# A change to a kernel

A Trainium2 kernel in Tile. Each change is traced through the code before it is run; then its result is given, and at the end why.

## The reference

~~~python
import jax, jax.numpy as jnp
from jax import lax
import numpy as np
D_MODEL = 1024
BATCH = 1
SEQ = 1024
DEPTH = 1
D_MIX = D_MODEL
HEAD_DIM = 64
ATTN_WIDTH = D_MIX // 2
CONV_WIDTH = D_MIX - ATTN_WIDTH
N_HEADS = ATTN_WIDTH // HEAD_DIM
N_KV_HEADS = 2
GQA_GROUP = N_HEADS // N_KV_HEADS
KV_WIDTH = N_KV_HEADS * HEAD_DIM
N_CONV_GROUPS = CONV_WIDTH // HEAD_DIM
WINDOW = 128
CONV_K = 3
IN_WIDTH = ATTN_WIDTH + 2 * KV_WIDTH + 3 * CONV_WIDTH
N_KEYS = 128
N_EXPERTS = N_KEYS * N_KEYS
PEER_HEADS = 8
PEER_TOPK = 16
D_KEY = 256
D_HALF = D_KEY // 2
PEER_CHUNK = 128
EPS = 1e-6
NEG = -1e30
kernel_name = "hybrid_swa_sink_shortconv_peer_adaln"
def rms_norm(x, g):
    x32 = x.astype(jnp.float32)
    y = x32 * lax.rsqrt(jnp.mean(x32 * x32, axis=-1, keepdims=True) + EPS)
    return (y * g.astype(jnp.float32)).astype(x.dtype)
def head_rms_norm(x, g, n_groups):
    shp = x.shape
    xh = x.reshape(shp[:-1] + (n_groups, HEAD_DIM))
    y = rms_norm(xh, g.reshape(n_groups, HEAD_DIM))
    return y.reshape(shp)
def modulate(h, shift, scale):
    return h * (1 + scale[:, None, :]) + shift[:, None, :]
def sliding_window_sink_attention(q, k, v, sinks):
    bsz, s_len = q.shape[0], q.shape[1]
    nb = s_len // WINDOW
    qb = q.reshape(bsz, nb, WINDOW, N_KV_HEADS, GQA_GROUP, HEAD_DIM)
    kb = k.reshape(bsz, nb, WINDOW, N_KV_HEADS, HEAD_DIM)
    vb = v.reshape(bsz, nb, WINDOW, N_KV_HEADS, HEAD_DIM)
    def with_prev(t):
        prev = jnp.pad(t[:, :-1], ((0, 0), (1, 0), (0, 0), (0, 0), (0, 0)))
        return jnp.concatenate([prev, t], axis=2)
    kk, vv = with_prev(kb), with_prev(vb)
    s = jnp.einsum('bnqkgd,bnjkd->bnkgqj', qb, kk).astype(jnp.float32) * (HEAD_DIM ** -0.5)
    qi = jnp.arange(WINDOW)[:, None]
    kj = jnp.arange(2 * WINDOW)[None, :]
    diff = qi + WINDOW - kj
    rel_ok = (diff >= 0) & (diff < WINDOW)
    blk = jnp.arange(nb)[:, None, None]
    valid = rel_ok[None] & ((blk > 0) | (kj[None] >= WINDOW))
    s = jnp.where(valid[None, :, None, None], s, NEG)
    sink = sinks.astype(jnp.float32).reshape(N_KV_HEADS, GQA_GROUP)[None, None, :, :, None, None]
    m = jnp.maximum(jnp.max(s, axis=-1, keepdims=True), sink)
    e = jnp.exp(s - m)
    p = e / (jnp.sum(e, axis=-1, keepdims=True) + jnp.exp(sink - m))
    o = jnp.einsum('bnkgqj,bnjkd->bnqkgd', p.astype(v.dtype), vv)
    return o.reshape(bsz, s_len, ATTN_WIDTH)
def short_gated_conv(b_gate, c_gate, u, conv_w):
    z = c_gate * u
    zp = jnp.pad(z, ((0, 0), (CONV_K - 1, 0), (0, 0)))
    s_len = z.shape[1]
    conv = zp[:, 0:s_len] * conv_w[0] + zp[:, 1:s_len + 1] * conv_w[1] + zp[:, 2:s_len + 2] * conv_w[2]
    return b_gate * conv
def peer_layer(h, w_query, peer_keys1, peer_keys2, peer_u, peer_v):
    bsz, s_len, d = h.shape
    t = bsz * s_len
    hf = h.reshape(t, d)
    q = (hf @ w_query).reshape(t, PEER_HEADS, D_KEY)
    s1 = jnp.einsum('thd,hnd->thn', q[..., :D_HALF], peer_keys1).astype(jnp.float32)
    s2 = jnp.einsum('thd,hnd->thn', q[..., D_HALF:], peer_keys2).astype(jnp.float32)
    v1, i1 = lax.top_k(s1, PEER_TOPK)
    v2, i2 = lax.top_k(s2, PEER_TOPK)
    cand = (v1[..., :, None] + v2[..., None, :]).reshape(t, PEER_HEADS, PEER_TOPK * PEER_TOPK)
    sc, ci = lax.top_k(cand, PEER_TOPK)
    e1 = jnp.take_along_axis(i1, ci // PEER_TOPK, axis=-1)
    e2 = jnp.take_along_axis(i2, ci % PEER_TOPK, axis=-1)
    idx = e1 * N_KEYS + e2
    gates = jax.nn.softmax(sc, axis=-1).astype(h.dtype)
    nchunk = t // PEER_CHUNK
    hc = hf.reshape(nchunk, PEER_CHUNK, d)
    ic = idx.reshape(nchunk, PEER_CHUNK, PEER_HEADS, PEER_TOPK)
    gc = gates.reshape(nchunk, PEER_CHUNK, PEER_HEADS, PEER_TOPK)
    def chunk_fn(args):
        hx, ix, gx = args
        u = peer_u[ix]
        a = jax.nn.gelu(jnp.einsum('td,thkd->thk', hx, u), approximate=False)
        vsel = peer_v[ix]
        return jnp.einsum('thk,thkd->td', gx * a, vsel)
    out = lax.map(chunk_fn, (hc, ic, gc))
    return out.reshape(bsz, s_len, d)
def setup_inputs(seed: int = 0) -> dict:
    key = jax.random.key(seed)
    ks = jax.random.split(key, 20)
    D = D_MODEL
    f32 = jnp.float32
    return {
        "x": jax.random.normal(ks[0], (BATCH, SEQ, D), f32),
        "c": jax.random.normal(ks[1], (BATCH, D), f32),
        "w_ada": jax.random.normal(ks[2], (D, 6 * D), f32) * D ** -0.5,
        "b_ada": jax.random.normal(ks[3], (6 * D,), f32) * 0.02,
        "norm1_g": 1.0 + 0.02 * jax.random.normal(ks[4], (D,), f32),
        "w_in": jax.random.normal(ks[5], (D, IN_WIDTH), f32) * D ** -0.5,
        "b_in": jax.random.normal(ks[6], (IN_WIDTH,), f32) * 0.02,
        "attn_sinks": jax.random.normal(ks[7], (N_HEADS,), f32) * 0.5,
        "conv_w": jax.random.normal(ks[8], (CONV_K, CONV_WIDTH), f32) * CONV_K ** -0.5,
        "attn_out_g": 1.0 + 0.02 * jax.random.normal(ks[9], (ATTN_WIDTH,), f32),
        "conv_out_g": 1.0 + 0.02 * jax.random.normal(ks[10], (CONV_WIDTH,), f32),
        "w_out": jax.random.normal(ks[11], (D_MIX, D), f32) * D_MIX ** -0.5,
        "b_out": jax.random.normal(ks[12], (D,), f32) * 0.02,
        "norm2_g": 1.0 + 0.02 * jax.random.normal(ks[13], (D,), f32),
        "w_query": jax.random.normal(ks[14], (D, PEER_HEADS * D_KEY), f32) * D ** -0.5,
        "peer_keys1": jax.random.normal(ks[15], (PEER_HEADS, N_KEYS, D_HALF), f32) * D_HALF ** -0.5,
        "peer_keys2": jax.random.normal(ks[16], (PEER_HEADS, N_KEYS, D_HALF), f32) * D_HALF ** -0.5,
        "peer_u": jax.random.normal(ks[17], (N_EXPERTS, D), f32) * D ** -0.5,
        "peer_v": jax.random.normal(ks[18], (N_EXPERTS, D), f32) * PEER_HEADS ** -0.5,
        "final_g": 1.0 + 0.02 * jax.random.normal(ks[19], (D,), f32),
    }
def reference(x, c, w_ada, b_ada, norm1_g, w_in, b_in, attn_sinks, conv_w, attn_out_g,
              conv_out_g, w_out, b_out, norm2_g, w_query, peer_keys1, peer_keys2,
              peer_u, peer_v, final_g):
    bsz, s_len, _ = x.shape
    for _layer in range(DEPTH):
        ada = jax.nn.silu(c) @ w_ada + b_ada
        shift1, scale1, gate1, shift2, scale2, gate2 = jnp.split(ada, 6, axis=-1)
        h = modulate(rms_norm(x, norm1_g), shift1, scale1)
        proj = h @ w_in + b_in
        o1 = ATTN_WIDTH
        o2 = o1 + KV_WIDTH
        o3 = o2 + KV_WIDTH
        o4 = o3 + CONV_WIDTH
        o5 = o4 + CONV_WIDTH
        q = proj[..., :o1].reshape(bsz, s_len, N_HEADS, HEAD_DIM)
        k = proj[..., o1:o2].reshape(bsz, s_len, N_KV_HEADS, HEAD_DIM)
        v = proj[..., o2:o3].reshape(bsz, s_len, N_KV_HEADS, HEAD_DIM)
        b_gate = proj[..., o3:o4]
        c_gate = proj[..., o4:o5]
        u_conv = proj[..., o5:]
        attn = head_rms_norm(sliding_window_sink_attention(q, k, v, attn_sinks), attn_out_g, N_HEADS)
        conv = head_rms_norm(short_gated_conv(b_gate, c_gate, u_conv, conv_w), conv_out_g, N_CONV_GROUPS)
        mix = jnp.concatenate([attn, conv], axis=-1) @ w_out + b_out
        x = x + gate1[:, None, :] * mix
        h2 = modulate(rms_norm(x, norm2_g), shift2, scale2)
        x = x + gate2[:, None, :] * peer_layer(h2, w_query, peer_keys1, peer_keys2, peer_u, peer_v)
    return rms_norm(x, final_g)
_drawn_inputs = setup_inputs
def setup_inputs(seed=0):
    import zlib
    import numpy as np
    out = dict(_drawn_inputs(seed))
    spreads = {}
    factors = {'norm1_g': 2.99,
     'b_in': 2.671,
     'attn_sinks': 173.701,
     'attn_out_g': 14.636,
     'conv_out_g': 14.258,
     'b_out': 10.459,
     'norm2_g': 10.682,
     'final_g': 21.519}
    for name, (base, spread) in spreads.items():
        noise = np.random.default_rng([zlib.crc32(name.encode()), seed]).standard_normal(out[name].shape)
        drawn = base * np.exp(spread * noise) if base else spread * noise
        out[name] = __import__('jax').numpy.asarray(drawn.astype(out[name].dtype))
    for name, factor in factors.items():
        out[name] = (out[name] * factor).astype(out[name].dtype)
    return out
~~~

## The kernel

This version passes the check below. Parts that the changes do not touch are left out, as marked.

~~~python
# ... lines 1 to 5 stand in the diff
from concourse.masks import make_identity
from concourse._compat import with_exitstack
F32 = mybir.dt.float32
F32R = mybir.dt.float32r
BF16 = mybir.dt.bfloat16
I32 = mybir.dt.int32
U32 = mybir.dt.uint32
AF = mybir.ActivationFunctionType
ALU = mybir.AluOpType
PSUM = bass.MemoryType.PSUM
P = 128
T = 1024
D = 1024
NT = T // P
NC = D // P
NK = 128
# ... lines 22 to 24 left out
SPARSE = [2, 6, 7]
DENSE = [0, 1, 3, 4, 5]
DENSE_CH = [(0, 3), (3, 2)]
GROUPS = [[0, 1, 2], [3, 4, 5], [6, 7]]
ND = len(DENSE)
WD = ND * P
TG = 32
NTG = WD // TG
CB = 4
# ... lines 34 to 41 left out
V_BIN = 48
# ... lines 43 to 50 left out
class Beside:
    def __init__(self, gen):
        self.gen, self.due, self.done = gen, 0.0, 0
    def run(self, cost, rate):
        self.due += cost * rate
        while self.due >= 1.0 and self.gen is not None:
            self.due -= 1.0
            self.done += 1
            if next(self.gen, None) is None:
                self.gen = None
    def rest(self):
        while self.gen is not None:
            self.run(1.0, 1.0)
# ... lines 64 to 82 left out
):
    nc = tc.nc
    cst = ctx.enter_context(tc.tile_pool(name="cst", bufs=1))
    dr = ctx.enter_context(tc.tile_pool(name="dr", bufs=1, space=bass.MemoryType.DRAM))
    ident = cst.tile([P, P], F32, name="ident")
# ... lines 88 to 96 left out
    sc = cst.tile([P, NC], F32, name="sc")
    nc.scalar.activation(sc, vec[:, V_C : V_C + NC], AF.Silu)
    acol = cst.tile([P, 48], F32, name="acol")
    A1 = cst.tile([P, NC], F32, name="A1")
    A2 = cst.tile([P, NC], F32, name="A2")
    gb = cst.tile([P, NC], F32, name="gb")
    zc = cst.tile([P, 4, 2], F32, name="zc")
    nc.vector.memset(zc, 0.0)
    hDH = cst.tile([P, NC, WD], F32R, name="hDH")
    hDL = cst.tile([P, NC, WD], F32R, name="hDL")
    x1_d = [dr.tile([P, D], F32, name=f"x1d{i}") for i in range(NT)]
    h2_d = {i: dr.tile([P, D], F32, name=f"h2d{i}") for i in SPARSE}
    a2_d = dr.tile([1, D], F32, name="a2_d")
    g2_d = dr.tile([1, D], F32, name="g2_d")
    s2_d = dr.tile([1, D], F32, name="s2_d")
    G_d = dr.tile([NTG, P, NK * TG], F32, name="G_d")
    idx = {}
    gates = {}
    def rms_rstd(srcs, dst, junk_pool, name):
        n = len(srcs)
        ss = cst.tile([P, n], F32, tag="ss", name=f"ss_{name}", bufs=2)
        for i, s in enumerate(srcs):
            junk = junk_pool.tile([P, D], BF16, tag="junk", name=f"junk_{name}{i}")
            nc.scalar.activation(junk, s, AF.Square, accum_out=ss[:, i : i + 1])
        rt = cst.tile([P, n], F32, tag="rt", name=f"rt_{name}", bufs=2)
        nc.scalar.activation(rt, ss, AF.Sqrt, scale=1.0 / D, bias=eps)
        nc.vector.reciprocal(dst, rt)
    def top16(vals, v, ix):
        nc.vector.max(v[:, 0:8], vals)
        nc.vector.max_index(ix[:, 0:8], v[:, 0:8], vals)
        nc.vector.match_replace(vals, v[:, 0:8], vals, LOW)
        nc.vector.max(v[:, 8:16], vals)
# ... lines 129 to 136 stand in the diff
        ps_t = pctx.enter_context(tc.tile_pool(name="ps_t", bufs=4, space=PSUM, reuse_waits="tile"))
        def bank(which, name):
            return (ps_a if which == "a" else ps_t).tile([P, 512], F32, tag="b", name=name)
        NS = 1 + max(len(g) for g in GROUPS)
        kT = fs.tile([P, NS * P], F32, name="kT")
        vt = fs.tile([P, NS, P], F32, name="vt")
        mask = fs.tile([P, 2 * P], F32, name="mask")
# ... lines 144 to 156 left out
        for i in range(7):
            pt = bank("t", f"selT_ps{i}")
            nc.tensor.transpose(pt[:14, :P], sel[:, i, :], ident)
            nc.vector.tensor_copy(selT[:, i, :], pt[:14, :P])
        iotaA = sl_.tile([P, 16, 64], BF16, name="iotaA")
# ... lines 162 to 164 left out
        class Weights:
            def __init__(self, key):
                self.src = [(w_in, k) for k in range(18)] + [(w_out, k) for k in range(NC)]
                self.src += [(w_query, k) for k in range(16)]
                self.key, self.at, self.ready = key, 0, []
# ... lines 170 to 192 left out
        class Front:
            def __init__(self, tiles, chunks, hH, hL, key):
                self.tiles, self.hH, self.hL, self.fp, self.key = tiles, hH, hL, None, key
                self.n = len(tiles)
                self.W = self.n * P
                self.chunks = [(a * P, n * P, a, n) for a, n in chunks]
                self.weights = Weights(key)
                self.cost = sum(24 * (w / 2350.0 + 0.014) for _, w, _, _ in self.chunks)
            def tmp(self, name):
                return self.fp.tile([P, self.W + 2], F32, tag="t", name=name, bufs=5)
            def sq(self, name):
                return self.fp.tile([P, 512], F32, tag="s", name=name, bufs=4)
            def big(self, name):
                return self.fp.tile([P, 8 * self.W], F32, tag="big", name=name, bufs=2)
            def lin(self, name):
                parts = self.weights.take()
                res = []
                for o, w, a, n in self.chunks:
                    ps = bank("a", f"lin_{self.key}{name}_{a}")
                    k = 0
                    for q, (H, L) in enumerate(parts):
                        for wt, h in ((H, self.hH), (H, self.hL), (L, self.hH)):
                            for c in range(NC // 2):
                                nc.tensor.matmul(
                                    ps[:, :w], wt[:, c, :], h[:, q * (NC // 2) + c, o : o + w],
                                    start=(k == 0), stop=(k == 3 * NC - 1),
                                )
# ... lines 220 to 260 stand in the diff
            def att_scores(self, j, qo):
                i = self.tiles[j]
                q0 = j * P
                lo = 0 if i > 0 else P
                wd = 2 * P - lo
                k0 = j * P if i > 0 else P
                def small(tag):
                    return cst.tile([P, 8], F32, tag=tag, name=f"{tag}{i}", bufs=2)
                mx = small("mx")
                S = []
                for m2 in range(2):
                    for kv in range(2):
                        ps = bank("t", f"S{i}_{m2}{kv}")
                        pr = slice(64 * kv, 64 * kv + 64)
                        for jj in range(2):
                            nc.tensor.matmul(
                                ps[:, jj * 256 : jj * 256 + wd],
# ... lines 278 to 283 left out
                        for jj in range(2):
                            h = 4 * kv + 2 * m2 + jj
                            nc.vector.tensor_tensor_reduce(
                                s[:, jj, lo:],
                                ps[:, jj * 256 : jj * 256 + wd],
# ... lines 289 to 291 left out
                                ALU.add,
# ... lines 293 to 316 left out
            def att_out(self, j, qo, S):
# ... lines 318 to 320 left out
                for kv in range(2):
                    for half in halves:
                        pt = bank("t", f"pT{i}_{kv}{half}")
# ... lines 324 to 340 left out
            def head_norm(self, mixr, m0, m1):
                key, n, W, nm = self.key, self.n, self.W, m1 - m0
                if nm > 1:
                    sq = self.big(f"sq{key}{m0}")[:, : nm * W]
                else:
                    sq = self.tmp(f"sq{key}{m0}")[:, :W]
                sq = sq.rearrange("p (m t) -> p m t", m=nm)
                ps = bank("a", f"hss{key}{m0}")
                for j in range(n):
                    tk = slice(j * P, (j + 1) * P)
                    nc.scalar.activation(sq[:, :, tk], mixr[:, m0:m1, tk], AF.Square)
                    for m in range(nm):
                        nc.tensor.matmul(
                            ps[:, j * 16 : j * 16 + 2 * nm], sq[:, m, tk], sel[:, m, : 2 * nm],
                            start=(m == 0), stop=(m == nm - 1),
                        )
                hc = fp_small(f"hc{key}{m0}")
                src = ps[:, : n * 16].rearrange("p (j h) -> p j h", h=16)[:, :, : 2 * nm]
                hv = hc[:, : n * 16].rearrange("p (j h) -> p j h", h=16)[:, :, : 2 * nm]
                nc.scalar.activation(hv, src, AF.Sqrt, scale=1.0 / 64, bias=eps)
                nc.vector.reciprocal(hv, hv)
                pt = bank("t", f"hT{key}{m0}")
                for j in range(n):
                    nc.tensor.transpose(
                        pt[: 2 * nm, j * P : (j + 1) * P], hc[:, j * 16 : j * 16 + 2 * nm], ident
                    )
                hr = self.fp.tile([16, W], F32, tag="hr", name=f"hr{key}{m0}")
                nc.scalar.copy(hr[: 2 * nm, :], pt[: 2 * nm, :W])
                for m in range(nm):
                    pb = bank("t", f"hb{key}_{m0 + m}")
                    nc.tensor.matmul(pb[:, :W], selT[: 2 * nm, m, :], hr[: 2 * nm, :], start=True, stop=True)
                    nc.vector.scalar_tensor_tensor(
# ... lines 373 to 379 stand in the diff
                    next(pre)
                    next(pre)
                    modulate1()
# ... lines 383 to 391 stand in the diff
                    nc.vector.tensor_copy(kT[:, :P], kT[:, prev * P : (prev + 1) * P])
                    nc.vector.tensor_copy(vt[:, 0, :], vt[:, prev, :])
                for blk in range(6):
                    bias = vec[:, V_BIN + blk : V_BIN + blk + 1]
                    if blk == B_K + 1:
                        vT = self.tmp(f"vT{key}")
                    res = self.lin(f"in{blk}")
                    yield "p", 0.9 * self.cost
                    for sl, ps, a, nn in res:
                        if blk < 4:
                            nc.scalar.activation(mixr[:, blk, sl], ps, AF.Identity, bias=bias)
                        elif blk == B_K:
                            o = P + sl.start
                            nc.scalar.activation(kT[:, o : o + nn * P], ps, AF.Identity, bias=bias)
                        else:
                            nc.scalar.activation(vT[:, sl], ps, AF.Identity, bias=bias)
                            pt = bank("t", f"vt{key}{a}")
                            for i in range(nn):
                                nc.tensor.transpose(
                                    pt[:, i * P : (i + 1) * P], vT[:, (a + i) * P : (a + i + 1) * P], ident
                                )
                            nc.scalar.copy(
                                vt[:, 1 + a : 1 + a + nn, :].rearrange("p a b -> p (a b)"), pt[:, : nn * P]
                            )
                    yield "p", 0.1 * self.cost
                pend = None
                nxt = 0
                for cb in range(4):
                    for kind in range(3):
                        blk = 6 + 3 * cb + kind
                        at = 3 * cb + kind
# ... lines 423 to 427 left out
                        bias = vec[:, V_BIN + blk : V_BIN + blk + 1]
# ... lines 429 to 460 left out
                while extra:
                    extra.pop(0)()
                self.head_norm(mixr, 7, 8)
                for m in range(8):
                    self.put(m, mixr[:, m, :])
                yield "p", 3.0
                x1 = self.load_x("x1")
                ss8 = cst.tile([P, n, NC], F32, tag="ss8", name=f"ss8_{key}")
                for m in range(NC):
                    o = self.tmp(f"os{key}_{m}")
                    res = self.lin(f"o{m}")
                    yield "p", 0.9 * self.cost
                    for sl, ps, a, nn in res:
                        nc.scalar.activation(
                            o[:, sl], ps, AF.Identity, scale=acol[:, 16 + m : 17 + m], bias=gb[:, m : m + 1]
                        )
                        pt = bank("t", f"oT{key}_{m}_{a}")
                        for i in range(nn):
                            nc.tensor.transpose(
                                pt[:, i * P : (i + 1) * P], o[:, (a + i) * P : (a + i + 1) * P], ident
                            )
                        xs = x1[:, a : a + nn, m * P : (m + 1) * P]
                        nc.vector.tensor_tensor(
                            xs, xs, pt[:, : nn * P].rearrange("p (a b) -> p a b", b=P), op=ALU.add
                        )
                        for i in range(n):
                            junk = gs.tile([P, D], BF16, tag="junk", name=f"junk2{key}_{m}_{i}")
                            nc.scalar.activation(
                                junk[:, :P], xs[:, i, :], AF.Square, accum_out=ss8[:, i, m : m + 1]
                            )
                    yield "p", 0.1 * self.cost
                rstd2 = cst.tile([P, n], F32, tag="rstd2", name=f"rstd2_{key}")
                ss2 = cst.tile([P, n], F32, tag="ss2", name=f"ss2_{key}")
                nc.vector.tensor_reduce(ss2, ss8, axis=mybir.AxisListType.X, op=ALU.add)
                nc.scalar.activation(ss2, ss2, AF.Sqrt, scale=1.0 / D, bias=eps)
# ... lines 496 to 501 stand in the diff
                if gathered:
                    bc = self.big(f"bc{key}")
                    nc.sync.dma_start(bc[:, 0:D], a2_d[0].partition_broadcast(P))
                    nc.sync.dma_start(bc[:, D : 2 * D], s2_d[0].partition_broadcast(P))
                    for j, i in gathered:
                        nc.vector.tensor_tensor(x1[:, j, :], x1[:, j, :], bc[:, 0:D], op=ALU.mult)
                        nc.vector.tensor_tensor(x1[:, j, :], x1[:, j, :], bc[:, D : 2 * D], op=ALU.add)
# ... lines 509 to 523 stand in the diff
                        pk = bank("t", f"pk{key}_{hs}_{a}")
                        for i in range(nn):
                            nc.tensor.matmul(
                                pk[:, i * P : (i + 1) * P],
                                qq[:, (a + i) * P : (a + i + 1) * P],
                                ky,
                                start=True,
                                stop=True,
                            )
                        nc.scalar.copy(S[:, sl], pk[:, : nn * P])
                    h, s = hs // 2, hs % 2
                    for j, i in enumerate(self.tiles):
                        if hs == 0:
                            tb[i] = sl_.tile([P, 2, 16, 8], BF16, tag="tb", name=f"tb{i}", bufs=ND)
                        if s == 0:
                            tvs[j] = sl_.tile([P, 2, 16], F32, tag=f"tv{j}", name=f"tv{i}_{h}", bufs=2)
                        ti = sl_.tile([P, 16], U32, tag="ti", name=f"ti{i}_{hs}", bufs=4)
                        top16(S[:, j * P : (j + 1) * P], tvs[j][:, s, :], ti)
                        nc.gpsimd.tensor_copy(tb[i][:, s, :, h], ti)
# ... lines 543 to 550 stand in the diff
                scv[i] = sl_.tile([P, 8, 16], F32, tag="scv", name=f"scv{i}", bufs=ND)
# ... lines 552 to 565 stand in the diff
            if i in SPARSE:
                gt = cst.tile([P, P], F32, tag="gates", name=f"gates{i}", bufs=len(SPARSE))
            else:
                gt = sl_.tile([P, P], F32, tag="gatesd", name=f"gates{i}")
            g3 = gt.rearrange("p (k h) -> p h k", h=8)
            nc.vector.tensor_tensor(g3, sc_, sc_[:, :, 0:1].to_broadcast([P, 8, 16]), op=ALU.subtract)
            nc.scalar.activation(gt, gt, AF.Exp)
            gsu = sl_.tile([P, 8], F32, tag="gs", name=f"gs{i}")
            nc.vector.tensor_reduce(gsu, g3, axis=mybir.AxisListType.X, op=ALU.add)
            nc.vector.reciprocal(gsu, gsu)
            gk = gt.rearrange("p (k h) -> p k h", h=8)
            nc.vector.tensor_tensor(gk, gk, gsu.unsqueeze(1).to_broadcast([P, 16, 8]), op=ALU.mult)
            gates[i] = gt
            cu = sl_.tile([P, P], U32, tag="cu", name=f"cu{i}")
            nc.vector.tensor_copy(cu.rearrange("p (k h) -> p k h", h=8), ci[i].rearrange("p h k -> p k h"))
            t0 = sl_.tile([P, P], U32, tag="t0", name=f"t0_{i}")
            nc.vector.tensor_scalar(t0, cu, 56.0, None, op0=ALU.add)
            nc.vector.tensor_scalar(t0, t0, 3, None, op0=ALU.logical_shift_right)
            fa = sl_.tile([P, P], F32, tag="fa", name=f"fa{i}")
            nc.vector.tensor_scalar(fa, t0, 8.0, 0.0, op0=ALU.subtract, op1=ALU.max)
            t1 = sl_.tile([P, P], F32, tag="t1", name=f"t1_{i}")
            nc.vector.tensor_scalar(t1, cu, 72.0, 0.0, op0=ALU.subtract, op1=ALU.max)
            ca = sl_.tile([P, P], BF16, tag="ca", name=f"ca{i}")
            nc.vector.tensor_tensor(ca, fa, t1, op=ALU.add)
# ... lines 590 to 593 left out
            cb = sl_.tile([P, P], BF16, tag="cb", name=f"cb{i}")
            nc.vector.tensor_tensor(cb, fa, t1, op=ALU.add)
            ef = []
            for s, cc in ((0, ca), (1, cb)):
                e = sl_.tile([P, P], F32, tag=f"e{s}", name=f"e{i}{s}")
                for q in range(2):
                    sl = slice(64 * q, 64 * q + 64)
# ... lines 601 to 627 left out
        def ada_col(n, acc):
            pt = bank("t", f"ada_c{n}")
# ... lines 630 to 639 left out
        def modulate1(fp):
            for n in range(4):
                ada_col(n, ada_acc(fp, n))
            nc.vector.scalar_tensor_tensor(
                A1, acol[:, 8:16], 1.0, vec[:, V_N1 : V_N1 + NC], op0=ALU.add, op1=ALU.mult
            )
        def ada_rest(fp, n):
            acc = ada_acc(fp, n)
            hs = slice((n % 2) * 512, (n % 2) * 512 + 512)
# ... lines 649 to 671 left out
        def dense_gates(gg, tiles):
            for i in tiles:
                yield from dense_gates1(gg, i)
        def dense_gates1(gg, i):
            e1, e2 = select(i)
            yield 10.0
            pt = bank("t", f"eT{i}")
# ... lines 679 to 685 left out
            for tg in range(P // TG):
                stg = gg.tile([P, NK, TG], F32, tag="stg", name=f"stg{i}_{tg}", bufs=2)
                for q in range(TG // 4):
# ... lines 689 to 713 left out
                    ps = bank("t", f"G{i}_{t0}")
# ... lines 715 to 730 left out
        def finish(i, acc):
            g2 = row(f"g2{i}")
            nc.sync.dma_start(g2, g2_d[0].partition_broadcast(P))
            xr = row(f"xr{i}")
            nc.sync.dma_start(xr, x1_d[i])
            yield
            yield
            nc.vector.tensor_tensor(acc, acc, g2, op=ALU.mult)
            yield
            nc.vector.tensor_tensor(acc, acc, xr, op=ALU.add)
            fg = row(f"fg{i}")
            nc.sync.dma_start(fg, final_g.partition_broadcast(P))
            yield
            ss = cst.tile([P, 1], F32, tag="ssf", name=f"ssf{i}", bufs=2)
            junk = gs.tile([P, D], BF16, tag="junk", name=f"junkf{i}")
            nc.scalar.activation(junk, acc, AF.Square, accum_out=ss)
            nc.scalar.activation(ss, ss, AF.Sqrt, scale=1.0 / D, bias=eps)
            yield
            yield
            r = cst.tile([P, 1], F32, tag="rf", name=f"rf{i}", bufs=2)
            nc.vector.reciprocal(r, ss)
            nc.vector.scalar_tensor_tensor(fg, acc, r, fg, op0=ALU.mult, op1=ALU.mult)
            yield
            nc.sync.dma_start(out[i * P : (i + 1) * P, :], fg)
        def choose(i):
            e1, e2 = select(i)
            ix = cst.tile([P, P], I32, tag="idx", name=f"idx{i}", bufs=len(SPARSE))
            nc.vector.scalar_tensor_tensor(ix, e1, 128.0, e2, op0=ALU.mult, op1=ALU.add)
            idx[i] = ix
        def sparse_experts():
            CH = 8
            nch = P // CH
            order, at = [], {}
            after = dict(zip(SPARSE, SPARSE[1:]))
            for i in SPARSE:
# ... lines 766 to 771 left out
                for c in range(nch):
                    last = order.index((i, "u", c * CH + CH - 1))
# ... lines 774 to 777 left out
            rows, hs, h2, acc, av, wv = [], {}, {}, {}, {}, {}
            fin = []
            def do(what, i, c):
                sl = slice(c * CH, c * CH + CH)
# ... lines 782 to 791 left out
            def gather(n):
# ... lines 793 to 807 left out
            for n, (i, which, j) in enumerate(order):
                while sent < n + len(rows_in):
                    gather(sent)
# ... lines 811 to 819 left out
                elif j == 0:
                    acc[i] = ps_g.tile([P, D], F32, tag="acc", name=f"acc{i}")
                    nc.vector.tensor_scalar(acc[i], t, wv[i][:, 0:1], None, op0=ALU.mult)
                else:
                    nc.vector.scalar_tensor_tensor(
                        acc[i], t, wv[i][:, j : j + 1], acc[i], op0=ALU.mult, op1=ALU.add
# ... lines 826 to 828 left out
                if which == "v" and j == P - 1:
                    fin.append(finish(i, acc[i]))
                elif fin and next(fin[0], 1) == 1:
                    fin.pop(0)
                yield 1.0
            for _ in fin[0]:
                yield 1.0
        def front(q, hH, hL):
            return Front(GROUPS[q], [(0, len(GROUPS[q]))], hH, hL, f"g{q}")
        fronts = [
# ... lines 839 to 885 stand in the diff
        Vr = {}
        Wp = {}
        Vp = {}
        Gt = {}
        def load_G(k, q):
            if q == 0:
                Gt[k] = dp.tile([P, NTG, CB * TG], F32, tag="G", name=f"Gb{k}", bufs=2)
            n = NTG // CB
            nc.sync.dma_start(
                Gt[k][:, q * n : (q + 1) * n, :],
                G_d.rearrange("g p f -> p g f")[:, q * n : (q + 1) * n, k * CB * TG : (k + 1) * CB * TG],
            )
        def fetch_U(b):
            raw = dp.tile([P, NC, P], F32, tag="U", name=f"U{b}", bufs=2)
            nc.sync.dma_start(raw.rearrange("p c j -> p (c j)"), peer_uT[b])
            Ur[b] = raw
        def split_U(b, part):
            if part == 0:
                H = dp.tile([P, NC, P], F32R, tag="UH", name=f"UH{b}", bufs=2)
                nc.scalar.copy(H, Ur[b])
                Up[b] = [H]
            else:
                L = dp.tile([P, NC, P], F32R, tag="UL", name=f"UL{b}", bufs=2)
                nc.gpsimd.tensor_tensor(L, Ur.pop(b), Up[b][0].bitcast(F32), op=ALU.subtract)
                Up[b].append(L)
        def fetch_V(b, hf):
            raw = dp.tile([P, 512], F32, tag="V", name=f"V{b}_{hf}", bufs=VRAW)
            nc.sync.dma_start(raw, peer_v[b * P : (b + 1) * P, hf * 512 : hf * 512 + 512])
            Vr[b, hf] = raw
        def split_V(v, part):
            b, hf = v
            if part == 0:
                H = dp.tile([P, 512], F32R, tag="VH", name=f"VH{b}_{hf}", bufs=2 * CB)
# ... lines 919 to 924 left out
        def A(b):
            UH, UL = Up.pop(b)
            w = dp.tile([P, WD], F32, tag="W", name=f"W{b}", bufs=2)
            for a, n in DENSE_CH:
                sl = slice(a * P, (a + n) * P)
                ps = ps_d.tile([P, 512], F32, tag="a", name=f"A{b}_{a}")
                k = 0
                for u, h in ((UH, hDH), (UH, hDL), (UL, hDH)):
                    for c in range(NC):
                        nc.tensor.matmul(
                            ps[:, : n * P], u[:, c, :], h[:, c, sl], start=(k == 0), stop=(k == 3 * NC - 1)
                        )
                        k += 1
                nc.scalar.activation(w[:, sl], ps[:, : n * P], AF.Gelu)
                yield n * 24 * (P / 2350.0 + 0.005)
            def weigh():
                g = Gt[b // CB][:, :, (b % CB) * TG : (b % CB + 1) * TG]
                w3 = w.rearrange("p (g t) -> p g t", t=TG)
                nc.vector.tensor_tensor(w3, w3, g, op=ALU.mult)
            def high():
                H = dp.tile([P, WD], F32R, tag="WH", name=f"WH{b}", bufs=CB + 1)
                nc.scalar.copy(H, w)
                Wp[b] = [H]
            def low():
                L = dp.tile([P, WD], F32R, tag="WL", name=f"WL{b}", bufs=CB + 1)
                nc.vector.tensor_tensor(L, w, Wp[b][0].bitcast(F32), op=ALU.subtract)
                Wp[b].append(L)
            posts.extend([weigh, high, low])
        def V(k, hf, t):
            hs = slice(hf * 512, hf * 512 + 512)
            ts_ = slice(t * P, (t + 1) * P)
            ps = ps_v.tile([P, 512], F32, tag="v", name=f"V{k}_{hf}_{t}")
            n = 0
            for b in range(k * CB, (k + 1) * CB):
                WH, WL = Wp[b]
                VH, VL = Vp[b, hf]
                for w, v in ((WH, VH), (WH, VL), (WL, VH)):
                    nc.tensor.matmul(ps, w[:, ts_], v, start=(n == 0), stop=(n == 3 * CB - 1))
# ... lines 963 to 971 stand in the diff
        for k in range(nk):
            if k + 1 < nk:
                seq.append(("A", (k + 1) * CB))
            if k + 1 < nk:
                seq += [("V", k, hf, t) for hf in range(2) for t in range(ND)]
            else:
                seq += [("V", k, hf, t) for t in range(ND) for hf in range(2)]
            if k + 1 < nk:
                seq += [("A", b) for b in range((k + 1) * CB + 1, (k + 2) * CB)]
        todo = [(b, hf) for hf in range(2) for b in range(CB)]
        ahead = iter([(b, hf) for k in range(nk) for hf in range(2) for b in range(k * CB, (k + 1) * CB)])
        posts, fins = [], []
        def fetch_next():
            v = next(ahead, None)
            if v is not None:
# ... lines 987 to 991 left out
        for _ in range(VRAW):
# ... lines 993 to 995 left out
        for u in seq:
            isA = u[0] == "A"
# ... lines 998 to 1000 left out
            if isA:
# ... lines 1002 to 1004 left out
                if b + 1 < NK:
# ... lines 1006 to 1012 left out
                for q, cost in enumerate(A(b)):
                    if q == 0:
                        if b + 1 < NK:
                            split_U(b + 1, 1)
                        if b + 2 < NK:
# ... lines 1018 to 1024 left out
                    yield cost
            else:
                _, k, hf, t = u
                last = (k + 1) * CB - 1
                if last not in Wp:
# ... lines 1030 to 1033 left out
                V(k, hf, t)
                for p in old[:2]:
                    p()
                yield 1.3
                for p in old[2:]:
                    p()
                for v in vs:
                    split_V(v, 1)
                    fetch_next()
                for f in fins[:]:
# ... lines 1044 to 1064 stand in the diff
    a = {k: np.asarray(v) for k, v in inp.items()}
    def cols(v):
        return v.reshape(-1, P).T
    heads = np.arange(512).reshape(2, 4, 64).transpose(1, 0, 2).reshape(-1)
    mixp = np.concatenate([heads, 512 + np.arange(512)])
    order = [np.arange(512)[heads], np.arange(512, 768)]
    for cb in range(4):
        for base in (1280, 1792, 768):
            order.append(base + P * cb + np.arange(P))
    inp_ = np.concatenate(order)
    def blocks(w):
        return w.reshape(NC, P, -1, P).transpose(2, 1, 0, 3).reshape(-1, P, NC * P)
# ... lines 1077 to 1092 left out
    return {
        "x": a["x"][0],
        "vecs": vecs,
        "w_ada": a["w_ada"].reshape(NC, P, 12, 512).transpose(2, 1, 0, 3),
# ... lines 1097 to 1108 left out
def kernel(**inputs):
# ... lines 1110 to 1115 left out
    for name, v in _layout(inputs).items():
        v = np.ascontiguousarray(v)
        arrays[f"in_{name}_dram"] = v
        args.append(
            nc.dram_tensor(f"in_{name}_dram", v.shape, mybir.dt.from_np(v.dtype), kind="ExternalInput").ap()
        )
    args.append(nc.dram_tensor("out_0_dram", (T, D), F32, kind="ExternalOutput").ap())
# ... lines 1123 to 1126 left out
~~~

## The check

Each version is built for the chip and then run in the instruction-level simulator with its race detector on. The run must end, and the outputs must be finite and agree with the reference within bounds. A version can fail by a data race, a semaphore race, a deadlock, NaN or inf, wrong values, a read of memory that it has not written, or a refusal by the build. The simulator fills memory that was never written with NaN and refuses most reads of bytes that still belong to an earlier tile. Tile gives a tile its slot at its first write; tiles of one tag take their slots in the order in which the code first writes them, while other ready work may be reordered; a deadlock over slots is found when the kernel is built.

## Change 1, to the kernel above

~~~diff
--- before.py
+++ after.py
@@ -1,5 +1,4 @@
 from contextlib import ExitStack
-from itertools import chain
 import concourse.bass as bass
 import concourse.tile as tile
 from concourse import mybir
@@ -129,8 +128,9 @@
         nc.vector.max_index(ix[:, 8:16], v[:, 8:16], vals)
     gp = ctx.enter_context(tc.tile_pool(name="gp", bufs=ROWS[0]))
     gs = ctx.enter_context(tc.tile_pool(name="gs", bufs=1))
+    slx = ExitStack()
     with ExitStack() as fctx:
-        sl_ = fctx.enter_context(tc.tile_pool(name="sl", bufs=1))
+        sl_ = slx.enter_context(tc.tile_pool(name="sl", bufs=1, side="right"))
         fs = fctx.enter_context(tc.tile_pool(name="fs", bufs=1))
         pctx = ExitStack()
         ps_a = pctx.enter_context(tc.tile_pool(name="ps_a", bufs=4, space=PSUM, reuse_waits="tile"))
@@ -220,41 +220,54 @@
                                 k += 1
                     res.append((slice(o, o + w), ps[:, :w], a, n))
                 return res
-            def put(self, c, hf, o=0):
+            def put(self, c, hf, o=0, beside=False):
                 sl = slice(o, o + hf.shape[1])
-                if c % 2:
+                if c % 2 or beside:
                     nc.scalar.copy(self.hH[:, c, sl], hf)
                 else:
                     nc.vector.tensor_copy(self.hH[:, c, sl], hf)
-                nc.vector.tensor_tensor(self.hL[:, c, sl], hf, self.hH[:, c, sl].bitcast(F32), op=ALU.subtract)
-            def norm_T(self, xb, rstd, A, sh, name, by=None, parts=None):
-                by = by or self
+                sub = nc.gpsimd if beside else nc.vector
+                sub.tensor_tensor(self.hL[:, c, sl], hf, self.hH[:, c, sl].bitcast(F32), op=ALU.subtract)
+            def norm_T(self, xb, rstd, A, sh, name, by=None, a=0, n=None, hT=None):
+                beside = by is not None
+                by, n = by or self, n or self.n
+                for c in range(NC):
+                    if hT is None:
+                        hf = by.tmp(f"hf_{self.key}{name}_{c}_{a}")[:, : n * P]
+                    else:
+                        hf = hT[:, c, :]
+                    pt = bank("t", f"nT_{self.key}{name}_{c}_{a}")
+                    for i in range(n):
+                        nc.tensor.transpose(pt[:, i * P : (i + 1) * P], xb[:, a + i, c * P : (c + 1) * P], ident)
+                    nc.scalar.activation(
+                        hf, pt[:, : n * P], AF.Identity, scale=A[:, c : c + 1], bias=sh[:, c : c + 1]
+                    )
+                    if hT is None:
+                        self.put(c, hf, a * P, beside)
+                    yield
+            def rows_norm(self, xb, rstd):
                 for i in range(self.n):
                     nc.scalar.activation(xb[:, i, :], xb[:, i, :], AF.Copy, scale=rstd[:, i : i + 1])
-                for a, n in parts or [(0, self.n)]:
-                    for c in range(NC):
-                        hf = by.tmp(f"hf_{self.key}{name}_{c}_{a}")[:, : n * P]
-                        pt = bank("t", f"nT_{self.key}{name}_{c}_{a}")
-                        for i in range(n):
-                            nc.tensor.transpose(
-                                pt[:, i * P : (i + 1) * P], xb[:, a + i, c * P : (c + 1) * P], ident
-                            )
-                        nc.scalar.activation(
-                            hf, pt[:, : n * P], AF.Identity, scale=A[:, c : c + 1], bias=sh[:, c : c + 1]
-                        )
-                        self.put(c, hf, a * P)
-                        yield
-            def first_norm(self, by=None, parts=None):
-                by = by or self
-                xb = by.load_x(f"xa{self.key}", self)
+            def first_norm(self, by=None, xb=None, hT=None):
+                xb = (by or self).load_x(f"xa{self.key}", self, xb)
                 yield
                 rstd1 = cst.tile([P, self.n], F32, tag=f"rstd1_{self.n}", name=f"rstd1_{self.key}", bufs=2)
                 rms_rstd([xb[:, i, :] for i in range(self.n)], rstd1, gs, f"n1_{self.key}")
                 yield
-                yield from self.norm_T(xb, rstd1, A1, acol[:, 0:8], "a", by, parts)
-            def load_x(self, name, of=None):
+                self.rows_norm(xb, rstd1)
+                yield
+                self.hT = hT
+                m = 0 if hT is None else hT.shape[2] // P
+                for a, n, h in ((0, m, hT), (m, self.n - m, None)):
+                    if n:
+                        yield from self.norm_T(xb, rstd1, A1, acol[:, 0:8], "a", by, a, n, h)
+            def put_all(self):
+                for c in range(NC):
+                    self.put(c, self.hT[:, c, :])
+            def load_x(self, name, of=None, xb=None):
                 of = of or self
-                xb = self.big(f"{name}{self.key}")[:, : 8 * of.W].rearrange("p (a d) -> p a d", d=D)
+                if xb is None:
+                    xb = self.big(f"{name}{self.key}")[:, : 8 * of.W].rearrange("p (a d) -> p a d", d=D)
                 for j, i in enumerate(of.tiles):
                     nc.sync.dma_start(xb[:, j, :], x[i * P : (i + 1) * P, :])
                 return xb
@@ -373,7 +386,7 @@
                         mixr[:, m0 + m, :], mixr[:, m0 + m, :], vec[:, V_MG + m0 + m : V_MG + m0 + m + 1], pb[:, :W],
                         op0=ALU.mult, op1=ALU.mult,
                     )
-            def run(self, prev=0, extra=None, modulate1=None, after=None, first=False):
+            def run(self, prev=0, extra=None, modulate1=None, after=None):
                 key, fp, W, n = self.key, self.fp, self.W, self.n
                 if modulate1 is not None:
                     pre = self.first_norm()
@@ -383,9 +396,6 @@
                     for _ in pre:
                         pass
                     yield "p", 3.0
-                elif first:
-                    for _ in self.first_norm():
-                        yield "p", 2.0
                 mixr = self.big(f"mixr{key}").rearrange("p (m t) -> p m t", m=8)
                 qo = mixr[:, 0:4, :]
                 if prev:
@@ -496,6 +506,7 @@
                 nc.vector.reciprocal(rstd2, ss2)
                 for j, i in enumerate(self.tiles):
                     nc.sync.dma_start(x1_d[i], x1[:, j, :])
+                self.rows_norm(x1, rstd2)
                 for _ in self.norm_T(x1, rstd2, A2, acol[:, 24:32], "b"):
                     pass
                 gathered = [(j, i) for j, i in enumerate(self.tiles) if i in SPARSE]
@@ -509,15 +520,18 @@
                         nc.sync.dma_start(h2_d[i], x1[:, j, :])
                 yield "p", 3.0
                 tvs = {}
-                pre = after.first_norm(self, [(1, after.n - 1), (0, 1)]) if after is not None else iter(())
+                pre = after() if after is not None else iter(())
                 for hs in range(16):
-                    if 3 <= hs < 5 + NC:
+                    for _ in range(0 if hs < 2 or hs == 15 else 2 if hs >= 9 else 1):
                         next(pre, None)
                     ky = fs.tile([P, P], F32, tag="key", name=f"key{key}_{hs}", bufs=2)
                     nc.sync.dma_start(ky, keysT[hs])
                     qq = self.tmp(f"qqs{key}_{hs}")
                     S = self.tmp(f"Sk{key}_{hs}")
                     res = self.lin(f"q{hs}")
+                    if hs == 15:
+                        for _ in pre:
+                            pass
                     yield "q", 0.9 * self.cost
                     for sl, ps, a, nn in res:
                         nc.scalar.copy(qq[:, sl], ps)
@@ -543,8 +557,6 @@
                         if s == 1:
                             pairs_head(i, h, tvs[j])
                     yield "q", 0.1 * self.cost
-                for _ in pre:
-                    pass
         scv, ci, tb = {}, {}, {}
         def pairs_head(i, h, tv):
             if h == 0:
@@ -552,14 +564,14 @@
                 ci[i] = sl_.tile([P, 8, 16], U32, tag="ci", name=f"ci{i}", bufs=ND)
             cand = sl_.tile([P, 80], F32, tag="cand", name=f"cand{i}_{h}", bufs=2)
             v1, v2 = tv[:, 0, :], tv[:, 1, :]
-            nc.vector.tensor_scalar(cand[:, 0:16], v2, v1[:, 0:1], None, op0=ALU.add)
-            nc.vector.tensor_tensor(
+            nc.gpsimd.tensor_tensor(cand[:, 0:16], v2, v1[:, 0:1].to_broadcast([P, 16]), op=ALU.add)
+            nc.gpsimd.tensor_tensor(
                 cand[:, 16:72].rearrange("p (a b) -> p a b", b=8),
                 v1[:, 1:8].unsqueeze(2).to_broadcast([P, 7, 8]),
                 v2[:, 0:8].unsqueeze(1).to_broadcast([P, 7, 8]),
                 op=ALU.add,
             )
-            nc.vector.tensor_scalar(cand[:, 72:80], v1[:, 8:16], v2[:, 0:1], None, op0=ALU.add)
+            nc.gpsimd.tensor_tensor(cand[:, 72:80], v1[:, 8:16], v2[:, 0:1].to_broadcast([P, 8]), op=ALU.add)
             top16(cand, scv[i][:, h, :], ci[i][:, h, :])
         def select(i):
             sc_ = scv[i]
@@ -839,47 +851,61 @@
             front(0, hDH[:, :, 0 : 3 * P], hDL[:, :, 0 : 3 * P]),
             front(1, hDH[:, :, 2 * P :], hDL[:, :, 2 * P :]),
         ]
+        def norm_ahead(fr, by, xb, hT):
+            yield from fr.first_norm(by, xb, hT)
+            if xb is None:
+                fr.put_all()
         with tc.tile_pool(name="f0", bufs=1) as f0:
             rest = [lambda n=n: ada_rest(f0, n) for n in range(4, 12)]
             fronts[0].fp = f0
-            for _ in fronts[0].run(extra=rest, modulate1=lambda: modulate1(f0), after=fronts[1]):
+            hT = f0.tile([P, NC, P], F32, name="hT0")
+            for _ in fronts[0].run(
+                extra=rest,
+                modulate1=lambda: modulate1(f0),
+                after=lambda: norm_ahead(fronts[1], fronts[0], None, hT),
+            ):
                 pass
         pctx.close()
         ps_g = ctx.enter_context(tc.tile_pool(name="ps_g", bufs=1, space=PSUM, reuse_waits="tile"))
         pctx = ExitStack()
         ps_a = pctx.enter_context(tc.tile_pool(name="ps_a2", bufs=2, space=PSUM, reuse_waits="tile"))
         ps_t = pctx.enter_context(tc.tile_pool(name="ps_t2", bufs=2, space=PSUM, reuse_waits="tile"))
-        gg = fctx.enter_context(tc.tile_pool(name="gg", bufs=1, reuse_waits="tile"))
+        gg = fctx.enter_context(tc.tile_pool(name="gg", bufs=1, reuse_waits="tile", side="right"))
         iota4 = gg.tile([P, NK, 4], BF16, name="iota4")
         nc.gpsimd.iota(
             iota4, pattern=[[1, NK], [0, 4]], base=0, channel_multiplier=0, allow_small_or_imprecise_dtypes=True
         )
         gather = Beside(sparse_experts())
         gates_of = Beside(dense_gates(gg, [0, 1]))
+        last = Front(GROUPS[2], [(0, 2)], None, None, "g2")
+        def ahead_of_last():
+            gates_of.rest()
+            st = gg.tile([P, NK, TG], F32, tag="stg", name="stg_x", bufs=2).rearrange("p a b -> p (a b)")
+            xb = st[:, 0 : 2 * D].rearrange("p (a d) -> p a d", d=D)
+            return norm_ahead(last, fronts[1], xb, st[:, 2 * D : 4 * D].rearrange("p (c t) -> p c t", c=NC))
         with tc.tile_pool(name="f1", bufs=1, reuse_waits="tile") as f1:
             fronts[1].fp = f1
-            for kind, cost in fronts[1].run(prev=3):
+            for kind, cost in fronts[1].run(prev=3, after=ahead_of_last):
                 gates_of.run(cost, RATE_G[kind, 1])
                 gather.run(cost, RATE_F[kind, 1])
-        gates_of = Beside(chain(gates_of.gen or (), dense_gates(gg, [3, 4, 5])))
+        gates_of = Beside(dense_gates(gg, [3, 4, 5]))
         with tc.tile_pool(name="f2", bufs=1, reuse_waits="tile") as f2:
-            hSH = f2.tile([P, NC, 2 * P], F32R, name="hSH")
-            hSL = f2.tile([P, NC, 2 * P], F32R, name="hSL")
-            fr = front(2, hSH, hSL)
-            fr.fp = f2
-            for kind, cost in fr.run(prev=3, first=True):
+            last.hH = f2.tile([P, NC, 2 * P], F32R, name="hSH")
+            last.hL = f2.tile([P, NC, 2 * P], F32R, name="hSL")
+            last.fp = f2
+            last.put_all()
+            for kind, cost in last.run(prev=3):
                 gates_of.run(cost, RATE_G[kind, 2])
                 gather.run(cost, RATE_F[kind, 2])
         print("gates left", gates_of.gen is not None, gates_of.done, "E", gather.done)
         gates_of.rest()
         choose(6)
-        choose(7)
         pctx.close()
     dp = ctx.enter_context(tc.tile_pool(name="dp", bufs=1, reuse_waits="tile"))
     ps_d = ctx.enter_context(tc.tile_pool(name="ps_d", bufs=2, space=PSUM, reuse_waits="tile"))
     ps_v = ctx.enter_context(tc.tile_pool(name="ps_v", bufs=2, space=PSUM, reuse_waits="tile"))
     rows_in += [dp] * (ROWS[1] - ROWS[0])
-    acc_d = dp.tile([P, ND, D], F32, name="acc_d")
+    accs = []
     def dense_experts():
         Up = {}
         Ur = {}
@@ -963,9 +989,9 @@
                     n += 1
             def post():
                 if k == 0:
-                    nc.vector.tensor_copy(acc_d[:, t, hs], ps)
+                    nc.vector.tensor_copy(accs[0][:, t, hs], ps)
                 else:
-                    nc.vector.tensor_tensor(acc_d[:, t, hs], acc_d[:, t, hs], ps, op=ALU.add)
+                    nc.vector.tensor_tensor(accs[0][:, t, hs], accs[0][:, t, hs], ps, op=ALU.add)
             posts.append(post)
         nk = NK // CB
         seq = [("A", b) for b in range(CB)]
@@ -1044,21 +1070,27 @@
                     if next(f, 1) == 1:
                         fins.remove(f)
                 if k + 1 == nk and hf == 0 and t > 0:
-                    fins.append(finish(DENSE[t - 1], acc_d[:, t - 1, :]))
+                    fins.append(finish(DENSE[t - 1], accs[0][:, t - 1, :]))
                 if t == ND - 1 and k + 1 < nk:
                     todo += [(b, hf) for b in range((k + 1) * CB, (k + 2) * CB)]
                 yield 1.3
         while posts:
             posts.pop(0)()
-        fins.append(finish(DENSE[-1], acc_d[:, ND - 1, :]))
+        fins.append(finish(DENSE[-1], accs[0][:, ND - 1, :]))
         for f in fins:
             for _ in f:
                 pass
     left = len(SPARSE) * 256 + 8 - gather.done
     total = NK * (7.3 + 2.6 * 2 * ND / CB) * SPREAD
     with tc.manual_schedule(engines=ORDERED):
-        for cost in dense_experts():
-            gather.run(cost, left / total)
+        for n, cost in enumerate(dense_experts()):
+            if n == 4:
+                choose(7)
+                slx.close()
+                ap = ctx.enter_context(tc.tile_pool(name="ap", bufs=1, reuse_waits="tile", side="right"))
+                accs.append(ap.tile([P, ND, D], F32, name="acc_d"))
+            if n >= 8:
+                gather.run(cost, left / total)
         gather.rest()
 def _layout(inp):
     import numpy as np
~~~

### Trace

1. The diff in order.
 - The import of `chain` goes.
 - Pool `sl` moves to the right side under its own stack `slx`.
 - `put` gains `beside` (ScalarE copy, GpSimd subtract). `norm_T` handles one part, optionally into `hT`. `rows_norm`, the `hT` split in `first_norm`, `put_all` and a given `xb` in `load_x` are new.
 - `run` loses `first`. The row scaling of `x1` is a separate call. `after` becomes a callable, stepped on a new timetable.
 - `pairs_head` does its three adds on GpSimd.
 - `f0` gains `hT0` [P, 8, 128] F32. `gg` goes right. `last` is built early and uses `stg_x` as storage.
 - `choose(7)` and `slx.close()` move to n == 4 of the dense loop. `acc_d` moves to pool `ap`. `gather.run` starts at n == 8.

2. Pool nesting. The right side opens `sl`, then `gg`; `fctx` closes `gg`, and `sl` is closed by `slx.close()`, after which `ap` opens. On the left, `fs` closes with `fctx`, and `dp` opens afterwards. Each side closes last-opened first.

3. First norm of front 0. Two `next(pre)` calls reach the yields after `load_x` and `rms_rstd`; then `modulate1()` writes `A1`. Afterwards come `rows_norm`, a new yield, and `norm_T`, the first reader of `A1`. With `hT=None`, m = 0: part (0, 0) is skipped and (0, 3) runs with `by=None`, so `beside` is False and every c = 0..7 is put. `A1` is written before it is read.

4. Does front 1's early norm overwrite columns that front 0 still reads? Front 0 has `hDH[:, :, 0:384]` and front 1 has `hDH[:, :, 256:640]`; the shared block is 256:384. For front 1, `hT.shape[2] // P` = 1, so part (0, 1) goes to `hT` with no put. Part (1, 2) puts at o = 128, width 256, which is columns 384:640 of `hDH`, outside front 0. The shared block is written only by `put_all`.

5. When does `put_all` run? Yields before it: 1 after the load, 1 after the sums, 1 after `rows_norm`, 8 for c of part 0 and 8 for part 1, 19 in all. Steps given: hs 0, 1 none; hs 2..8 one each, 7; hs 9..14 two each, 12; hs 15 none. That is 19, so the generator stands at its last yield. At hs 15 `res = self.lin(...)` is issued first and then `for _ in pre: pass` runs `put_all`. All readers of block 2 (lin q0..q15) precede the overwrite in program order, and Tile turns write-after-read into waits. An exact fit, and not early.

6. Buffers of that early norm. `xa` takes a `big` slot of front 0 (bufs=2) after `x1` and `bc`. The last reads of `x1` are the `h2_d` DMAs, already issued. `hf` from `by.tmp` is 386 wide, 256 used. It is written and consumed inside one step, so the five "t" slots have no circular hold against `qq` and `S`, which are first written after the step. `hT0` is fully written for c = 0..7 before `put_all` reads it, and `f0` closes afterwards.

7. Operands of `put(..., beside=True)`. GpSimd reads `hf` and `hH` viewed as F32, and writes `hL` as F32R, all in SBUF. PSUM, which the Trainium skill's PSUM page closes to GpSimd, is not involved: `pt` is read by ScalarE only.

8. `pairs_head`. Three GpSimd adds on F32: output 16 from v2 plus broadcast v1[0]; output 56 as 7x8; output 8 from v1[8:16] plus broadcast v2[0]. The 16 + 56 + 8 = 80 columns cover `cand`. Addends are the same, so fp32 results are unchanged. VectorE `top16` reads afterwards across engines with a Tile wait. No partition crosses a Q7 core, so the consecutive-Pool hazard in the Trainium skill's GPSIMD page does not arise.

9. `ahead_of_last`. Called as `after()` inside `fronts[1].run`. `gates_of.rest()` drains another generator, so there is no reentry; later `gates_of.run` calls find `gen` None. `stg_x` is 128 * 32 = 4096 F32: `xb` takes 0:2048 as [P, 2, 1024], and `hT` takes 2048:4096 as [P, 8, 256]. m = 2, so only part (0, 2, hT) runs, with 11 yields under 19 steps. No put touches `last.hH` while it is None, because `hT` is given. In `norm_ahead`, `xb` is not None, so `put_all` is left to the f2 block, where `hSH` and `hSL` are assigned first.

10. Can tag `stg` with 2 slots lock or clobber? The four stages each of tiles 0 and 1 are issued before `stg_x`, whose DMA waits for its slot's former release. Nothing takes "stg" again until `dense_gates(gg, [3, 4, 5])`. Its first stage uses the other slot and its second waits for the reads of `last.put_all()`, issued before the loop. The order in the code matches the release order, so no cycle forms.

11. `last.run(prev=3)`: `modulate1` is None, so it goes straight to `mixr` and `lin`. The lin operands are `hSH[:, 0..7, 0:256]`, all written by `put_all` at width 256. The previous K/V come from slot 3 of `kT` and `vt`, as front 1 left them.

12. The moved `choose(7)`. `dense_experts` yields twice per A block, so A(0..3) gives n = 0..7. At n == 4 `choose(7)` runs, before the first `gather.run` at n = 8; thus `idx[7]` and `gates[7]` exist before any further gather step. Gathers in the front phases ran at the unchanged rates and needed nothing of tile 7, since `choose(7)` formerly came after them too. The printed part of `select` takes from `sl_` and `cst` only, both open. Lines 601 to 627 are left out; a PSUM bank there would meet a closed pool, which the printed lines do not show.

13. `accs[0]`. Its first use is a post of V(0, 0, 0), which follows A(4) in `seq` and is past n = 8; `accs` is filled at n == 4. For k = 0 `tensor_copy` writes each (t, hs) before the adds of k = 1. The bytes may be `sl`'s old ones; their last readers are in `choose(7)`, earlier in program order, and Tile waits on release.

14. Space. `hT0` adds 4096 bytes in `f0`, a phase without `gg`. In the dense phase `sl` stands beside `dp` where `acc_d` took 5 * 1024 * 4 = 20480 bytes. The printed `sl` tags give roughly 15 KiB (iotaA 2048, tb, scv, ci 2560 each, and so on) plus unseen temporaries, so the total cannot be formed. Afterwards `ap` takes 20480, what `acc_d` took before.

15. Weighing. No printed line gives a certain fault. The riskiest new access is `put_all` overwriting `hDH[:, :, 256:384]` while front 0's query products read it; it is closed by `for _ in pre` standing after `self.lin(f"q{hs}")` at hs == 15 and by the count of 19 steps. What remains is the unseen part of `select` and the space beside `sl`. The forecast is a pass.

Verdict before the run: it passes the check (chance of passing: 83 in 100).

### Result

The version passed the check.

## Why change 1 passed

A near version gave wrong values:

~~~text
output 0 (1, 1024, 1024): relative error 6.527e-02 (under 2e-2 is asked for); farthest at (0, 290, 148): 25.10116958618164 for -39.31162643432617
~~~

From that version to this one:

~~~diff
--- before.py
+++ after.py
@@ -523,7 +523,5 @@
                 pre = after() if after is not None else iter(())
                 for hs in range(16):
-                    if hs >= 2:
-                        next(pre, None)
-                    if hs >= 10:
+                    for _ in range(0 if hs < 2 or hs == 15 else 2 if hs >= 9 else 1):
                         next(pre, None)
                     ky = fs.tile([P, P], F32, tag="key", name=f"key{key}_{hs}", bufs=2)
~~~

The weak place is `fr.put_all()` in `norm_ahead`. It rewrites `hDH` and `hDL` columns 256:384 with tile 3, while front 0 still needs tile 2 there for `self.lin(f"q{hs}")`.

The generator has 19 yields before `put_all`: 3 in `first_norm`, then 8 for part (0, 1) and 8 for part (1, 2). The passing loop steps it 7 times at hs 2 to 8 and 12 times at hs 9 to 14, which is 19, and not at all at hs 15. `put_all` then runs from `for _ in pre: pass`, which stands after `res = self.lin(f"q{hs}")` at hs 15.

The near version gave 18 steps by the end of hs 14 and two more at hs 15, before `lin`. The 20th resumed past the last yield and ran `put_all` ahead of q15. That product then read tile 3's activations for tile 2. The message fits: the farthest error is at row 290, and tile 2 is rows 256 to 383.

The rule comes from the code. Tile orders the accesses as they are written, so a write issued too early is synchronised and yet gives finite wrong values, with no race to report.

On a chip. No chip run of this version is shown, and a pass in the simulator leaves that open.

The trace in hindsight. The forecast was right. Step 5 decided it: 19 yields against 19 steps, with `put_all` after the last `lin`. Step 4 had already named the shared block 256:384. The recount agrees with both. The result settles, for the build and simulator, the two doubts left in step 15: the left-out part of `select` in step 12, and the space total that step 14 could not form. Those two rested on lines not printed.

To carry over. When a generator stepped by a loop ends in an overwrite of a buffer that the loop still reads, count its yields against every `next` call, up to the last read in the last trip. The step after the last yield is the one that runs the overwrite.
